# A change to a kernel

A Trainium2 kernel in Tile for eight cores. Each change is traced through the code before it is run; then its result is given, and at the end why.

## The reference

~~~python
import jax, jax.numpy as jnp
from jax import lax
import numpy as np
D_MODEL = 2048
BATCH = 1
SEQ = 1024
DEPTH = 1
D_MIX = D_MODEL
RWKV_W = D_MIX // 2
HGRN_W = D_MIX - RWKV_W
RWKV_HEAD = 64
RWKV_HEADS = RWKV_W // RWKV_HEAD
HGRN_EXPAND = 128
HGRN_HEADS = HGRN_W // HGRN_EXPAND
HGRN_DV = HGRN_W // HGRN_HEADS
DECAY_LORA = 96
A_LORA = 96
CHUNK = 64
NORM_EPS = 1e-6
LNX_EPS = 64e-5
N_RWKV_COLS = 4 * RWKV_W + DECAY_LORA + A_LORA
N_HGRN_COLS = 4 * HGRN_W
N_IN = N_RWKV_COLS + N_HGRN_COLS
kernel_name = "hymba_rwkv7_hgrn2_layer"
def rmsnorm(x, g, eps=NORM_EPS):
    xf = x.astype(jnp.float32)
    y = xf * lax.rsqrt(jnp.mean(xf * xf, axis=-1, keepdims=True) + eps)
    return (y * g.astype(jnp.float32)).astype(x.dtype)
def token_shift(p):
    return jnp.pad(p[:, :-1], ((0, 0), (1, 0), (0, 0)))
def rwkv7_mix(pr, mu, w0, w2, a0, a2, k_k, k_a, r_k, lnx_w, lnx_b):
    B, T, _ = pr.shape
    H, N = RWKV_HEADS, RWKV_HEAD
    pm = pr + mu * (token_shift(pr) - pr)
    idx = np.cumsum([RWKV_W, RWKV_W, RWKV_W, RWKV_W, DECAY_LORA])
    r, k, v, gate, wd, ad = jnp.split(pm, idx, axis=-1)
    w_log = -jax.nn.softplus(-(w0 + jnp.tanh(wd) @ w2)) - 0.5
    decay = jnp.exp(-jnp.exp(w_log))
    a = jax.nn.sigmoid(a0 + ad @ a2)
    kk = (k * k_k).reshape(B, T, H, N)
    kk = kk / jnp.maximum(jnp.linalg.norm(kk, axis=-1, keepdims=True), 1e-12)
    k = k * (1.0 + (a - 1.0) * k_a)
    hs = lambda z: z.reshape(B, T, H, N)
    r4, k4, v4, d4, a4 = hs(r), hs(k), hs(v), hs(decay), hs(a)
    avec = -kk
    bvec = kk * a4
    def step(S, inp):
        rt, wt, kt, vt, at, bt = inp
        Sa = jnp.einsum('bhvk,bhk->bhv', S, at)
        S = S * wt[:, :, None, :] + Sa[..., None] * bt[:, :, None, :] + vt[..., None] * kt[:, :, None, :]
        y = jnp.einsum('bhvk,bhk->bhv', S, rt)
        return S, y
    tm = lambda z: jnp.transpose(z, (1, 0, 2, 3))
    S0 = jnp.zeros((B, H, N, N), jnp.float32)
    _, y = lax.scan(step, S0, (tm(r4), tm(d4), tm(k4), tm(v4), tm(avec), tm(bvec)))
    y = jnp.transpose(y, (1, 0, 2, 3))
    mean = jnp.mean(y, axis=-1, keepdims=True)
    var = jnp.mean(jnp.square(y - mean), axis=-1, keepdims=True)
    y = (y - mean) * lax.rsqrt(var + LNX_EPS)
    y = y.reshape(B, T, RWKV_W) * lnx_w + lnx_b
    bonus = jnp.sum(r4 * k4 * r_k, axis=-1, keepdims=True) * v4
    y = y + bonus.reshape(B, T, RWKV_W)
    return y * jax.nn.silu(gate)
def hgrn2_mix(ph, lb, norm_g):
    B, T, _ = ph.shape
    H, DK, DV, C = HGRN_HEADS, HGRN_EXPAND, HGRN_DV, CHUNK
    nC = T // C
    q, f_raw, i, gate = jnp.split(ph, 4, axis=-1)
    f = lb + (1.0 - lb) * jax.nn.sigmoid(f_raw)
    k = 1.0 - f
    logf = jnp.log(f)
    def chunked(z, d):
        return jnp.transpose(z.reshape(B, nC, C, H, d), (1, 0, 3, 2, 4))
    qc, kc, vc = chunked(q, DK), chunked(k, DK), chunked(i, DV)
    Gc = jnp.cumsum(chunked(logf, DK), axis=-2)
    causal = (jnp.arange(C)[:, None] >= jnp.arange(C)[None, :])[None, None, :, :, None]
    def step(S, inp):
        qt, kt, vt, Gt = inp
        G_last = Gt[:, :, -1, :]
        inter = jnp.einsum('bhtk,bhkv->bhtv', qt * jnp.exp(Gt), S)
        Dlt = Gt[:, :, :, None, :] - Gt[:, :, None, :, :]
        E = jnp.where(causal, jnp.exp(jnp.where(causal, Dlt, 0.0)), 0.0)
        A = jnp.einsum('bhtk,bhsk,bhtsk->bhts', qt, kt, E)
        intra = jnp.einsum('bhts,bhsv->bhtv', A, vt)
        kdec = kt * jnp.exp(G_last[:, :, None, :] - Gt)
        S = S * jnp.exp(G_last)[..., None] + jnp.einsum('bhsk,bhsv->bhkv', kdec, vt)
        return S, inter + intra
    S0 = jnp.zeros((B, H, DK, DV), jnp.float32)
    _, o = lax.scan(step, S0, (qc, kc, vc, Gc))
    o = jnp.transpose(o, (1, 0, 3, 2, 4)).reshape(B, T, H, DV)
    o = o * lax.rsqrt(jnp.mean(o * o, axis=-1, keepdims=True) + NORM_EPS)
    o = o.reshape(B, T, HGRN_W) * norm_g
    return o * jax.nn.silu(gate)
def setup_float32(seed: int = 0) -> dict:
    key = jax.random.key(0)
    ks = jax.random.split(key, 20)
    f32 = jnp.float32
    nrm = lambda k, s, sc: (jax.random.normal(k, s, f32) * sc)
    return {
        "x": nrm(ks[0], (BATCH, SEQ, D_MODEL), 1.0),
        "norm_g": 1.0 + nrm(ks[1], (DEPTH, D_MODEL), 0.02),
        "w_in": nrm(ks[2], (DEPTH, D_MODEL, N_IN), D_MODEL ** -0.5),
        "mu": jax.random.uniform(ks[3], (DEPTH, N_RWKV_COLS), f32, 0.0, 1.0),
        "w0": jax.random.uniform(ks[4], (DEPTH, RWKV_W), f32, -4.0, 0.0),
        "w2": nrm(ks[5], (DEPTH, DECAY_LORA, RWKV_W), 0.1),
        "a0": nrm(ks[6], (DEPTH, RWKV_W), 0.1),
        "a2": nrm(ks[7], (DEPTH, A_LORA, RWKV_W), 0.1),
        "k_k": 0.85 + nrm(ks[8], (DEPTH, RWKV_W), 0.02),
        "k_a": 1.0 + nrm(ks[9], (DEPTH, RWKV_W), 0.02),
        "r_k": nrm(ks[10], (DEPTH, RWKV_HEADS, RWKV_HEAD), 0.1),
        "lnx_w": 1.0 + nrm(ks[11], (DEPTH, RWKV_W), 0.02),
        "lnx_b": nrm(ks[12], (DEPTH, RWKV_W), 0.01),
        "hgrn_norm_g": 1.0 + nrm(ks[13], (DEPTH, HGRN_W), 0.02),
        "lb_param": nrm(ks[14], (DEPTH + 1, HGRN_W), 0.1),
        "w_out": nrm(ks[15], (DEPTH, D_MIX, D_MODEL), D_MIX ** -0.5),
        "final_g": 1.0 + nrm(ks[16], (D_MODEL,), 0.02),
    }
def reference_float32(x, norm_g, w_in, mu, w0, w2, a0, a2, k_k, k_a, r_k, lnx_w, lnx_b,
              hgrn_norm_g, lb_param, w_out, final_g):
    f32 = jnp.float32
    lbs = jnp.cumsum(jax.nn.softmax(lb_param.astype(f32), axis=0), axis=0)
    h = x
    for l in range(DEPTH):
        hn = rmsnorm(h, norm_g[l])
        p = (hn @ w_in[l]).astype(f32)
        pr, ph = p[..., :N_RWKV_COLS], p[..., N_RWKV_COLS:]
        y_r = rwkv7_mix(pr, mu[l].astype(f32), w0[l].astype(f32), w2[l].astype(f32),
                        a0[l].astype(f32), a2[l].astype(f32), k_k[l].astype(f32),
                        k_a[l].astype(f32), r_k[l].astype(f32), lnx_w[l].astype(f32),
                        lnx_b[l].astype(f32))
        y_h = hgrn2_mix(ph, lbs[l], hgrn_norm_g[l].astype(f32))
        y = jnp.concatenate([y_r, y_h], axis=-1).astype(h.dtype)
        h = h + y @ w_out[l]
    return rmsnorm(h, final_g)
_first_inputs = setup_float32
def setup_float32(seed=0):
    import zlib
    import numpy as np
    out = dict(_first_inputs(seed))
    spreads = {}
    factors = {'a0': 4.554,
     'k_k': 8.0,
     'k_a': 8.0,
     'lnx_w': 8.0,
     'lnx_b': 8.0,
     'hgrn_norm_g': 7.459,
     'final_g': 2.899}
    for name, (base, spread) in spreads.items():
        noise = np.random.default_rng([zlib.crc32(name.encode()), seed]).standard_normal(out[name].shape)
        drawn = base * np.exp(spread * noise) if base else spread * noise
        out[name] = __import__('jax').numpy.asarray(drawn.astype(out[name].dtype))
    for name, factor in factors.items():
        out[name] = (out[name] * factor).astype(out[name].dtype)
    return out
_narrow_inputs = setup_float32
def setup_float32(seed=0):
    out = dict(_narrow_inputs(seed))
    wider = {'k_k': 11.39,
     'k_a': 3.76,
     'lnx_w': 5.09,
     'lnx_b': 10.34,
     'hgrn_norm_g': 4.25,
     'final_g': 3.26}
    for name, times in wider.items():
        mean = out[name].mean()
        out[name] = (mean + times * (out[name] - mean)).astype(out[name].dtype)
    return out
_drawn_inputs = setup_float32
def setup_float32(seed=0):
    import zlib
    import numpy as np
    out = dict(_drawn_inputs(seed))
    spreads = {}
    factors = {}
    for name, (base, spread) in spreads.items():
        noise = np.random.default_rng([zlib.crc32(name.encode()), seed]).standard_normal(out[name].shape)
        drawn = base * np.exp(spread * noise) if base else spread * noise
        out[name] = __import__('jax').numpy.asarray(drawn.astype(out[name].dtype))
    for name, factor in factors.items():
        out[name] = (out[name] * factor).astype(out[name].dtype)
    return out
def setup_inputs():
    return {k: jnp.asarray(v).astype(jnp.bfloat16) for k, v in setup_float32(0).items()}
def reference(**inputs):
    out = reference_float32(**{k: v.astype(jnp.float32) for k, v in inputs.items()})
    return jax.tree.map(lambda v: v.astype(jnp.bfloat16), out)
~~~

## The kernel

This version passes the check below. Parts that the changes do not touch are left out, as marked.

~~~python
from contextlib import ExitStack
from concourse import mybir
import concourse.bass as bass
from concourse.libnrt import (
    PhysicalAddress,
    get_dma_mask_from_physical,
    logical_to_physical_core_id,
)
from concourse.kernels.custom_comms.mesh import (
    tile_mesh_allgather_device,
    tile_mesh_alltoall_device,
)
F32 = mybir.dt.float32
BF = mybir.dt.bfloat16
AF = mybir.ActivationFunctionType
OP = mybir.AluOpType
RG = [list(range(8))]
ALL = ("core_a", "core_b", "hbm")
RK_COLS = 4096 + 192
NORM_EPS = 1e-6
LNX_EPS = 64e-5
C_W = 0.6065306597126334
# ... lines 23 to 38 left out
def kernel(tc, ins, outs):
    nc = tc.nc
    V, A, G, T, S = nc.vector, nc.scalar, nc.gpsimd, nc.tensor, nc.sync
# ... lines 42 to 44 left out
    NS = mybir.DependencyInfo(mybir.DependencyClass.NoSync, mybir.DependencyReason.SCHED_ONLY)
    SY = mybir.DependencyInfo(mybir.DependencyClass.Sync, mybir.DependencyReason.DATA)
    with ExitStack() as es:
        cp = es.enter_context(tc.sbuf_pool(name="const", bufs=1))
        pp = es.enter_context(tc.psum_pool(name="psum", bufs=1))
        def C(shape, dt, name):
            return cp.tile(shape, dt, name=name)
        def H(shape, dt, name, bufs=1, tag=None):
            return hp.tile(shape, dt, name=name, tag=tag or name, bufs=bufs)
        def P(shape, dt, name, tag):
            return pp.tile(shape, dt, name=name, tag=tag, bufs=2)
# ... lines 56 to 59 left out
        def flat(t):
            return t[:].rearrange("p a b -> p (a b)")
# ... lines 62 to 77 left out
        def load_w(j, eng=S):
            base = j * 1024 if j < 4 else RK_COLS + (j - 4) * 1024
            return eng.dma_start(out=ws[j][:], in_=w_v[:, :, bass.ds(pid * 128 + base, 128)])
        wl_i = S.dma_start(out=wl, in_=w_lo)
        tc.add_manual_dep(wl_i.ins, xl_i.ins.name, NS, reason="the tokens first")
        ws1_i = load_w(1)
        tc.add_manual_dep(ws1_i.ins, wl_i.ins.name, NS, reason="in order")
# ... lines 85 to 94 left out
        def sel(ap, pattern, base, cm, op=OP.is_ge, fill=0.0):
            return G.affine_select(ap, ap, pattern, op, fill, base=base, channel_multiplier=cm)
        def grp(ap, g, lo, hi):
            ng = 128 // g
            n = ap.shape[1] // ng
            sel(ap, [[-g, ng], [0, n]], -lo, 1)
            return sel(ap, [[g, ng], [0, n]], hi - 1, -1)
# ... lines 102 to 129 left out
        for d_, s_ in ploads[5:]:
            ld = S.dma_start(out=d_, in_=s_)
            tc.add_manual_dep(ld.ins, ws1_i.ins.name, NS, reason="in order")
# ... lines 133 to 163 left out
        for kq in range(4):
# ... lines 165 to 175 left out
            tc.add_manual_dep(i_.ins, hn_i.ins.name, NS, reason="the first half goes first")
            hn1_i = i_
        hna_t = [cp.tile([128, 8256], BF, name=f"hna{h}") for h in range(2)]
        hna0 = hna_t[0][:, 0:8192].rearrange("p (g r k j) -> p g r k j", g=2, r=8, k=16)
        hna1 = hna_t[1][:, 0:8192].rearrange("p (r g k j) -> p r g k j", r=8, g=2, k=16)
        def gather(dst, src, stream):
            tile_mesh_allgather_device(tc, dst, src, "R P F -> S P R F", replica_groups=RG, stream=stream)
# ... lines 183 to 186 left out
        tc.add_manual_dep(pml_i.ins, pt_i.ins.name, NS, reason="the tokens first")
        i_ = V.tensor_copy(par[:, 32:34], pml[:])
        tc.add_manual_dep(i_.ins, hn_i.ins.name, NS, reason="the tokens first")
# ... lines 190 to 227 left out
        def full(name, v, dt=BF):
            t = C([128, 128], dt, name)
            i_ = G.memset(t[:], v)
            tc.add_manual_dep(i_.ins, lor_i.ins.name, SY, reason="the gathers go first")
            return t
# ... lines 233 to 241 left out
        LEVELS = (2, 4, 8, 16, 32, 64)
        m_p, p1b = {}, {}
        for m in LEVELS:
            m_p[m] = C([128, 64], BF, f"m_p{m}")
            i_ = G.memset(m_p[m][:], 1.0)
            tc.add_manual_dep(i_.ins, lor_i.ins.name, SY, reason="the gathers go first")
# ... lines 248 to 251 left out
            tc.add_manual_dep(i_.ins, lor_i.ins.name, NS, reason="the norm goes first")
# ... lines 253 to 266 left out
        for j in (0, 2, 5, 6, 4, 3, 7):
            ld = load_w(j)
            tc.add_manual_dep(ld.ins, lor_i.ins.name, SY, reason="the gathers go first")
        hn1_go = G.tensor_copy(hn[0:1, 1024:1025], hn[0:1, 1024:1025])
        tc.add_manual_dep(hn1_go.ins, ld.ins.name, SY, reason="the sections go first")
        gather(hna_t[1][:, 0:8192].rearrange("p (r f) -> p r f", r=8), hn[:, 1024:2048], 3)
        scr = C([1, 1], BF, "scr")
        hn1_in = G.tensor_copy(scr[:], hna_t[1][0:1, 0:1])
        m_h = {}
        for m in (8, 4):
            m_h[m] = C([128, 128], BF, f"m_h{m}")
            ms = G.memset(m_h[m][:], 0.0)
            if m == 8:
                tc.add_manual_dep(ms.ins, lor_i.ins.name, SY, reason="the gathers go first")
            else:
                tc.add_manual_dep(ms.ins, mask_i.ins.name, NS, reason="in order")
# ... lines 283 to 286 left out
        tc.add_manual_dep(ms.ins, mask_i.ins.name, NS, reason="in order")
        grp(m_d4[:], 4, 0, 4)
        sel(m_d4[:], [[1, 128]], 0, -1)
        def pc(i):
            return par[:, i : i + 1]
        def dc(i):
            return der[:, i : i + 1]
        def firsts(r0, r1, a0, a1, e0, e1):
            return lora[:, r0:r1, a0:a1, 1 + 33 * e0 : 2 + 33 * (e1 - 1) : 33]
        def lasts(r0, r1, e0, e1):
            return lora[:, r0:r1, :, 33 * e0 : 1 + 33 * (e1 - 1) : 33]
# ... lines 298 to 318 left out
        for a_ in phase_a:
            tc.add_manual_dep(pre6.ins, a_.ins.name, NS, reason="act table order")
        exps = []
        def act(*a, **k):
            i_ = A.activation(*a, **k)
            if a[2] in (AF.Exp, AF.Ln):
                exps.append(i_)
                tc.add_manual_dep(i_.ins, pre6.ins.name, NS, reason="act table order")
            return i_
        hp = es.enter_context(tc.sbuf_pool(name="half", bufs=1, reuse_waits="tile"))
        late = [
            (wo[:], ins["w_out"][0].rearrange("(k p) c -> p k c", p=128)),
            (xres[:], x[0].rearrange("(n t) d -> t n d", t=128)[:, :, bass.ds(pid * 256, 256)]),
            (fg[:], ins["final_g"][:].unsqueeze(0).to_broadcast([128, 256])),
        ]
        for d_, s_ in late:
            ld = S.dma_start(out=d_, in_=s_)
            tc.add_manual_dep(ld.ins, hn1_in.ins.name, SY, reason="the gathers go first")
# ... lines 337 to 343 left out
        def v4(ap):
            return ap.rearrange("p (b t) -> p b t", b=4)
        def proj(h, j):
            ps = P([128, 512], F32, "proj", "proj")
            if h == 0 and j == 1:
# ... lines 349 to 353 left out
                for i_ in pw_mm:
                    tc.add_manual_dep(i_.ins, mm_i.ins.name, NS, reason="the projection goes first")
# ... lines 356 to 360 left out
        def mixed(h, j):
# ... lines 362 to 369 left out
            if first and j != 1:
                tc.add_manual_dep(cp_i.ins, phase_a[-1].ins.name, NS, reason="lora first")
# ... lines 372 to 376 left out
        def sigm(o, z):
            e_ = H([128, 512], F32, "sg", 2)
            zc = H([128, 512], BF, "tmp", 2)
            V.tensor_scalar(zc[:], z[:], -40.0, None, OP.max)
            act(e_[:], zc[:], AF.Exp, scale=-1.0)
            act(e_[:], e_[:], AF.Ln, bias=1.0)
            act(o[:], e_[:], AF.Exp, scale=-1.0)
        def tokmajor(src, dst, tag):
            pt = P([128, 4, 128], BF, "ptk", tag)
            for b in range(4):
                T.transpose(pt[:, b, :], src[:, 128 * b : 128 * b + 128], ident[:])
            act(dst, pt[:], AF.Copy)
        def rwkv(h):
            R = {}
# ... lines 391 to 461 left out
            def hs(t, hd):
                return t[:, 4 * hd : 4 * hd + 4, :]
# ... lines 464 to 472 left out
                def hc(ap, q):
                    if len(ap.shape) == 3:
                        return ap.rearrange("p i (g q m) -> p i g q m", q=2, m=m)[:, :, :, q, :]
                    return ap.rearrange("p (g q m) -> p g q m", q=2, m=m)[:, :, q, :]
                def pgm(ap):
                    return ap.rearrange("p i (g m) -> p i g m", m=m)
# ... lines 479 to 514 left out
            for b in range(4):
                for hd in range(2):
                    sl = slice(64 * hd, 64 * hd + 64)
                    T.matmul(px[:, b, sl], lhsT=ak[:, 4 * hd + b, :], rhs=vx_t[:, b, sl], start=True, stop=True)
            act(xa[:, :, 0, :], px[:], AF.Copy)
            ua = H([128, 4, 2, 128], BF, "ua", 1, "tm")
            for bb in range(2):
                pu = P([128, 2, 2, 128], F32, "pu", "inv")
                for b2 in range(2):
                    for hd in range(2):
                        b, sl = 2 * bb + b2, slice(64 * hd, 64 * hd + 64)
                        T.matmul(pu[:, b2, :, sl], lhsT=tt[:, 4 * hd + b, :], rhs=xa[:, b, :, sl], start=True, stop=True)
                act(ua[:, 2 * bb : 2 * bb + 2], pu[:], AF.Copy)
            pm = P([128, 4, 128], F32, "pm", "inv")
# ... lines 529 to 534 left out
            for hd in range(2):
                sl = slice(64 * hd, 64 * hd + 64)
                V.tensor_tensor(mbd[sl, :, sl], pm[sl, :, sl], ident[sl, sl].unsqueeze(1).to_broadcast([64, 4, 64]), OP.add)
                V.tensor_tensor(nbd[sl, :, sl], pnn[sl, :, sl], wr[sl, 2, :].unsqueeze(2).to_broadcast([64, 4, 64]), OP.mult)
            pr = P([128, 4, 128], F32, "pr", "rg")
            for b in range(4):
                for hd in range(2):
                    sl = slice(64 * hd, 64 * hd + 64)
                    T.matmul(pr[sl, b, :], lhsT=ua[:, b, 1, sl], rhs=rb[:, 4 * hd + b, :], start=True, stop=True)
            rt = H([128, 4, 128], BF, "rt", 1, "e_c")
            V.tensor_tensor(rt[:], pr[:], v4(rh[:]), OP.add)
            py = P([128, 4, 128], F32, "py", "rg")
            for b in range(4):
                for hd in range(2):
                    sl = slice(64 * hd, 64 * hd + 64)
                    T.matmul(py[sl, b, :], lhsT=ua[:, b, 0, sl], rhs=rb[:, 4 * hd + b, :], start=b == 0, stop=False, skip_group_check=True)
                    T.matmul(py[sl, b, :], lhsT=vx_t[:, b, sl], rhs=rkm[:, 4 * hd + b, :], start=False, stop=False, skip_group_check=True)
            st = state["r"]
            if h == 1:
                st0_ = H([128, 128], BF, "st", 6)
                V.tensor_scalar(st0_[:], st[:], wr[:, 0, 0:1], None, OP.mult)
                st = st0_
            for b in range(4):
                if not (h == 1 and b == 3):
                    pst = P([128, 128], F32, "pst", "inv")
                    T.matmul(pst[:], lhsT=mbd[:, b, :], rhs=st[:], start=True, stop=True)
                    stn = H([128, 128], BF, "st", 6)
                    V.scalar_tensor_tensor(stn[:], pst[:], wr[:, 2, b : b + 1], nbd[:, b, :], OP.mult, OP.add)
                T.matmul(py[:, b, :], lhsT=st[:], rhs=rt[:, b, :], start=False, stop=b == 3, skip_group_check=True)
                st = stn
            state["r"] = st
            R["py"], R["bon"] = py, bon
            return R
        def group_norm(R):
            py, bon = R["py"], R["bon"]
            yb = H([128, 512], BF, "yb", 2, "tmp")
            act(yb[:], py[:].rearrange("p b t -> p (b t)"), AF.Copy)
            pc_ = P([128, 512], F32, "pc_", "rg")
            T.matmul(pc_[:], lhsT=cen[:], rhs=yb[:], start=True, stop=True)
            ysq = H([128, 512], BF, "tmp", 2)
            act(ysq[:], pc_[:], AF.Square)
            pv = P([128, 512], F32, "pv", "rg")
            T.matmul(pv[:], lhsT=bd64[:], rhs=ysq[:], start=True, stop=True)
            rv = H([128, 512], F32, "fr")
            act(rv[:], pv[:], AF.Ln, bias=cb[:, 1:2])
            act(rv[:], rv[:], AF.Exp, scale=-0.5)
            yn = H([128, 512], BF, "yn", 2)
            V.tensor_tensor(yn[:], pc_[:], rv[:], OP.mult)
            V.tensor_scalar(yn[:], yn[:], pc(11), pc(12), OP.mult, OP.add)
            V.tensor_tensor(yn[:], yn[:], bon[:], OP.add)
            return yn
        def gate_r(h):
            gx = mixed(h, 3)
            gs = H([128, 512], BF, "gs", 1, "e_n")
            sigm(gs, gx)
            return gx, gs
        def gate_h(h):
            pg = proj(h, 7)
            hg = H([128, 512], BF, "hgt", 1, "hq")
            act(hg[:], pg[:], AF.Copy)
            gh = H([128, 512], BF, "gh", 1, "e_p")
            sigm(gh, hg)
            return hg, gh
        def fill(am, mask, ps):
            V.copy_predicated(am[:], mask[:].bitcast(mybir.dt.uint16).unsqueeze(1).to_broadcast([128, 4, 128]), ps[:])
        def hgrn(h):
            pf = proj(h, 5)
            fe = H([128, 512], F32, "fe")
            act(fe[:], pf[:], AF.Relu, bias=cb[:, 3:4])
            act(fe[:], fe[:], AF.Exp, scale=-1.0, bias=cb[:, 3:4])
            fs_ = H([128, 512], F32, "f32b")
            act(fs_[:], fe[:], AF.Ln, bias=1.0)
            act(fs_[:], fs_[:], AF.Exp, scale=-1.0)
            hk = H([128, 512], BF, "hk")
            V.scalar_tensor_tensor(hk[:], fe[:], dc(13), fs_[:], OP.mult, OP.mult)
            act(fs_[:], fs_[:], AF.Ln, scale=dc(13), bias=dc(14))
            gg = H([128, 512], F32, "gg")
            V.tensor_tensor_scan(gg[:], scm2[:].rearrange("p b t -> p (b t)"), fs_[:], 0.0, OP.mult, OP.add)
            g4 = v4(gg[:])
            kd = H([128, 512], BF, "kd")
            for b in range(4):
                act(kd[:, 128 * b : 128 * b + 128], gg[:, 128 * b : 128 * b + 128], AF.Exp, scale=-1.0, bias=gg[:, 128 * b + 127 : 128 * b + 128])
            V.tensor_tensor(kd[:], kd[:], hk[:], OP.mult)
            kd_t = H([128, 4, 128], BF, "kd_t")
            tokmajor(kd, kd_t[:], "hg")
            egc = H([128, 4], F32, "egc")
            act(egc[:], g4[:, :, 127], AF.Exp)
            pi = proj(h, 6)
            hv = H([128, 512], BF, "hv")
            act(hv[:], pi[:], AF.Copy)
            hv_t = H([128, 4, 128], BF, "hv_t")
            tokmajor(hv, hv_t[:], "hg")
            pks = P([128, 4, 128], F32, "pks", "hg")
            for b in range(4):
                T.matmul(pks[:, b, :], lhsT=kd_t[:, b, :], rhs=hv_t[:, b, :], start=True, stop=True)
            hsb = H([128, 4, 128], BF, "hsb")
            V.tensor_copy(hsb[:, 0, :], hs_f[:])
            for b in range(4):
                if h == 0 or b < 3:
                    V.scalar_tensor_tensor(hs_f[:], hs_f[:], egc[:, b : b + 1], pks[:, b, :], OP.mult, OP.add)
                if b < 3:
                    G.tensor_copy(hsb[:, b + 1, :], hs_f[:])
            pqr = proj(h, 4)
            hq = H([128, 512], BF, "hq")
            act(hq[:], pqr[:], AF.Copy)
            q0 = H([128, 512], BF, "q0")
            act(q0[:], gg[:], AF.Exp)
            V.tensor_tensor(q0[:], q0[:], hq[:], OP.mult)
            pa1 = P([128, 4, 128], F32, "pa1", "hg")
            T.matmul(pa1[:], lhsT=zer[:], rhs=hq[:], start=True, stop=False, skip_group_check=True)
            for m in (64, 32, 16, 8, 4):
                ng = 512 // (2 * m)
                def sp(t, q):
                    return t[:].rearrange("p (g q m) -> p g q m", q=2, m=m)[:, :, q, :]
                dd = H([128, 512], F32, "dd", 3)
                gvw = gg[:].rearrange("p (g w) -> p g w", w=2 * m)
                G.tensor_tensor(
                    dd[:].rearrange("p (g w) -> p g w", w=2 * m), gvw, gvw[:, :, m - 1 : m].to_broadcast([128, ng, 2 * m]), OP.subtract
                )
                ee = H([128, 512], BF, "ee", 7)
                act(sp(ee, 0), sp(dd, 0), AF.Exp, scale=-1.0)
                act(sp(ee, 1), sp(dd, 1), AF.Exp)
                V.tensor_tensor(sp(ee, 0), sp(ee, 0), sp(hk, 0), OP.mult)
                V.tensor_tensor(sp(ee, 1), sp(ee, 1), sp(hq, 1), OP.mult)
                if m >= 16:
                    for b in range(4):
                        for g in range(64 // m):
                            o = 2 * m * g
                            T.matmul(
                                pa1[o : o + m, b, o + m : o + 2 * m],
                                lhsT=ee[:, 128 * b + o : 128 * b + o + m],
                                rhs=ee[:, 128 * b + o + m : 128 * b + o + 2 * m],
                                start=False, stop=(m == 16 and b == 3 and g == 3), skip_group_check=True,
                            )
                    if m == 16:
                        am = H([128, 4, 128], BF, "am")
                        act(am[:], pa1[:], AF.Copy)
                else:
                    pl_ = P([128, 4, 128], F32, "plv", "hg")
                    for b in range(4):
                        eb = ee[:, 128 * b : 128 * b + 128]
                        T.matmul(pl_[:, b, :], lhsT=eb, rhs=eb, start=True, stop=True)
                    fill(am, m_h[m], pl_)
            d4 = H([128, 512], F32, "dd", 3)
            gv4 = gg[:].rearrange("p (g w) -> p g w", w=4)
            G.tensor_tensor(d4[:].rearrange("p (g w) -> p g w", w=4), gv4, gv4[:, :, 1:2].to_broadcast([128, 128, 4]), OP.subtract)
            qd = H([128, 512], BF, "ee", 7)
            kdd = H([128, 512], BF, "ee", 7)
            act(qd[:], d4[:], AF.Exp)
            act(kdd[:], d4[:], AF.Exp, scale=-1.0)
            V.tensor_tensor(qd[:], qd[:], hq[:], OP.mult)
            V.tensor_tensor(kdd[:], kdd[:], hk[:], OP.mult)
            pd = P([128, 4, 128], F32, "plv", "hg")
            for b in range(4):
                sl = slice(128 * b, 128 * b + 128)
                T.matmul(pd[:, b, :], lhsT=kdd[:, sl], rhs=qd[:, sl], start=True, stop=True)
            fill(am, m_d4, pd)
            po = P([128, 4, 128], F32, "po", "hg")
            for b in range(4):
                T.matmul(po[:, b, :], lhsT=hsb[:, b, :], rhs=q0[:, 128 * b : 128 * b + 128], start=True, stop=False)
                T.matmul(po[:, b, :], lhsT=hv_t[:, b, :], rhs=am[:, b, :], start=False, stop=True)
            osq = H([128, 512], BF, "osq", 7, "ee")
            act(osq[:], po[:].rearrange("p b t -> p (b t)"), AF.Square)
            pms = P([128, 512], F32, "pms", "hg")
            T.matmul(pms[:], lhsT=on128[:], rhs=osq[:], start=True, stop=True)
            rm = H([128, 512], F32, "fe")
            act(rm[:], pms[:], AF.Ln, bias=cb[:, 2:3])
            act(rm[:], rm[:], AF.Exp, scale=-0.5)
            on = H([128, 512], BF, "on", 2)
            V.scalar_tensor_tensor(on[:], po[:].rearrange("p b t -> p (b t)"), pc(13), rm[:], OP.mult, OP.mult)
            return on
        yrt = {}
        for ty in range(2):
            yrt[0, ty, 0] = yr0[:, 4096 * ty : 4096 * ty + 4096].rearrange("p (r t) -> p r t", r=8)
        for (ty, u), j in (((0, 0), 1), ((0, 1), 0), ((1, 0), 2), ((1, 1), 5)):
            yrt[1, ty, u] = flat(ws[j]).rearrange("p (r t) -> p r t", r=8)
        def exchange(h, ty, y, g):
            V.tensor_tensor(y[:], y[:], g[0][:], OP.mult)
            V.tensor_tensor(y[:], y[:], g[1][:], OP.mult)
            if h == 0:
                gather(yrt[0, ty, 0], y[:], ty)
            else:
                for u in range(2):
                    gather(yrt[1, ty, u], y[:, 256 * u : 256 * u + 256], 4 + 2 * ty + u)
        last = {}
        def after(eng, i_):
            if eng in last:
                tc.add_manual_dep(i_.ins, last[eng].ins.name, NS, reason="order of the output stage")
            last[eng] = i_
        def part(n, ps, ty):
            for k in range(8 * ty, 8 * ty + 8):
                if n < 4:
                    l_ = yrt[0, ty, 0][:, k % 8, 128 * n : 128 * n + 128]
                else:
                    l_ = yrt[1, ty, (n - 4) // 2][:, k % 8, 128 * (n % 2) : 128 * (n % 2) + 128]
                i_ = T.matmul(ps, lhsT=l_, rhs=wo[:, k, :], start=k == 0, stop=k == 15)
                if n > 4 and k % 8 == 0:
                    tc.add_manual_dep(i_.ins, last["t"].ins.name, NS, reason="one piece after another")
            last["t"] = i_
        opp = {}
        def first_type(n):
            opp[n] = P([128, 256], F32, "oproj", "inv" if n in (3, 6, 7) else "proj")
            part(n, opp[n], 0)
        def outproj(n):
            if n < 4:
                first_type(n)
            part(n, opp[n], 1)
            ob = H([128, 258], BF, "ob", 4)
            hs = H([128, 256], F32, "hs", 2)
            after("v", V.tensor_tensor(hs[:], opp[n][:], xres[:, n, :], OP.add))
            hsq = H([128, 256], BF, "hsq", 2)
            after("a", act(hsq[:], hs[:], AF.Square, accum_out=ob[:, 256:258].bitcast(F32)))
            after("v", V.tensor_tensor(ob[:, 0:256], hs[:], fg[:], OP.mult))
            obs[n] = ob[:]
        obs = {}
        oas = [hna_t[n // 4][:, 2064 * (n % 4) : 2064 * (n % 4) + 2064].rearrange("p (r c) -> p r c", r=8) for n in range(8)]
        def home(pieces, also=()):
            for n in pieces:
                V.memset(oas[n][:, :, 256:258], 0.0)
            if pieces[-1] == 7:
                for t in hna_t:
                    V.memset(t[:, 8192:8256], 0.0)
            return tc.collective(replica_groups=RG, shared_outs=[*also, *(oas[m] for m in pieces)], sems=len(pieces) + len(also), stream=("home", pieces[0]))
        def send_home(cc, all_, pieces):
            sems = [cc.sems[all_.index(m)] for m in pieces]
            for arm in tc.SwitchCoreId([mybir.EngineType.Pool]):
                r, node = arm.logical % 8, arm.node_id_4
                phys = [logical_to_physical_core_id(arm.logical - r + i, node) for i in range(8)]
                masks = [get_dma_mask_from_physical(p, phys[0]) for p in phys]
                dest = PhysicalAddress.from_phys(phys[0], node_id=node)
                for m, sem in zip(pieces, sems):
                    cc.remote_dma(
                        oas[m].bitcast(F32)[:, r, :], obs[m].bitcast(F32), remote_sem=sem,
                        dma_engine_mask=masks[r], pid=dest.pnc, routing_id=dest.rid,
                    )
                if r == 0:
                    for m, sem in zip(pieces, sems):
                        cc.wait_inc(sem, sum(k.bit_count() for k in masks), acquire=[oas[m].bitcast(F32)])
        srs = {}
        def stats(n):
            sr = srs[n] = H([128, 2], F32, "sr", 4)
            after("v", V.reduce_sum(sr[:, 0:1], oas[n][:, :, 256:258].bitcast(F32).rearrange("p r o -> p (r o)"), axis=mybir.AxisListType.X))
            after("a", act(sr[:, 1:2], sr[:, 0:1], AF.Ln, scale=1.0 / 2048, bias=cb[:, 2:3]))
            after("a", act(sr[:, 1:2], sr[:, 1:2], AF.Exp, scale=-0.5))
        def write(n):
            ov = oas[n][:, :, 0:256]
            after("v", V.tensor_scalar(ov, ov, srs[n][:, 1:2], None, OP.mult))
            return S.dma_start(out=out[0, 128 * n : 128 * n + 128, :].rearrange("t (r c) -> t r c", r=8), in_=ov)
        def last_gate():
            gz = H([128, 512], BF, "gs", 1, "e_n")
            for u in range(2):
                sl = slice(256 * u, 256 * u + 256)
                ps = P([128, 256], F32, "ph", "rg")
                for k in range(16):
                    T.matmul(ps[:], lhsT=ws[7][:, k, :], rhs=hna1[:, 4 * u : 4 * u + 4, :, k, :], start=k == 0, stop=k == 15)
                zc = H([128, 256], BF, "tmp", 2)
                V.tensor_scalar(zc[:], ps[:], -40.0, None, OP.max)
                e_ = H([128, 256], F32, "sg", 2)
                act(e_[:], zc[:], AF.Exp, scale=-1.0)
                act(e_[:], e_[:], AF.Ln, bias=1.0)
                act(e_[:], e_[:], AF.Exp, scale=-1.0)
                V.tensor_tensor(gz[:, sl], e_[:], ps[:], OP.mult)
            return gz
        R0 = rwkv(0)
        o0 = hgrn(0)
        exchange(0, 0, group_norm(R0), gate_r(0))
        exchange(0, 1, o0, gate_h(0))
        R1 = rwkv(1)
        o1 = hgrn(1)
        exchange(1, 0, group_norm(R1), gate_r(1))
        outproj(0)
        outproj(1)
        with home([0, 1]) as cc:
            send_home(cc, [0, 1], [0, 1])
        gz = last_gate()
        stats(0)
        write(0)
        late = [2, 3, 4, 5, 6, 7]
        with home(late, [yrt[1, 1, 0], yrt[1, 1, 1]]) as cc:
            for u in range(2):
                sl = slice(256 * u, 256 * u + 256)
                after("v", V.tensor_tensor(o1[:, sl], o1[:, sl], gz[:, sl], OP.mult))
                inc = cc.remote_dma_broadcast_einops(yrt[1, 1, u], o1[:, sl], remote_sem=cc.sems[6 + u], repeat="R P F -> S P R F")
                cc.wait_inc(cc.sems[6 + u], inc, acquire=[yrt[1, 1, u]])
            outproj(2)
            outproj(3)
            send_home(cc, late, [2, 3])
            stats(1)
            write(1)
            for n in (4, 5):
                first_type(n)
            outproj(4)
            outproj(5)
            send_home(cc, late, [4, 5])
            for n in (2, 3):
                stats(n)
                write(n)
            for n in (6, 7):
                first_type(n)
            outproj(6)
            stats(4)
            write(4)
            outproj(7)
            send_home(cc, late, [6, 7])
        for n in range(5, 8):
            stats(n)
            write(n)
~~~

## The check

Each version is built for the chip and then run in the instruction-level simulator with its race detector on. The run must end, and the outputs must be finite and agree with the reference within bounds. A version can fail by a data race, a semaphore race, a deadlock, NaN or inf, wrong values, a read of memory that it has not written, or a refusal by the build. The simulator fills memory that was never written with NaN and refuses most reads of bytes that still belong to an earlier tile. Tile gives a tile its slot at its first write; tiles of one tag take their slots in the order in which the code first writes them, while other ready work may be reordered; a deadlock over slots is found when the kernel is built. The race detector takes semaphore waits and drains, with what follows from them, as order. Queue order serves between TensorE's matmuls and transposes, except in the row-tile case below; on another engine it does not order a compute instruction's write after an earlier compute instruction's read, whatever the distance. It also counts as data races, when nothing orders them, two engines on one PSUM bank and 32-partition quadrant, reads included; two matmuls from different row tiles of one tiling mode into one bank and quadrant; and two Pool instructions in which different Q7 cores both read or both write the same 16 partitions, the cores being counted from each operand's start partition. A wait on an engine's compute instruction covers its earlier compute instructions. Most reads of SBUF or PSUM bytes last written under another tensor's name are refused, padding included.

## Change 1, to the kernel above

~~~diff
--- before.py
+++ after.py
@@ -751,9 +751,8 @@
         def home(pieces, also=()):
             for n in pieces:
                 V.memset(oas[n][:, :, 256:258], 0.0)
-            if pieces[-1] == 7:
-                for t in hna_t:
-                    V.memset(t[:, 8192:8256], 0.0)
+            if pieces[-1] % 4 == 3:
+                V.memset(hna_t[pieces[-1] // 4][:, 8192:8256], 0.0)
             return tc.collective(replica_groups=RG, shared_outs=[*also, *(oas[m] for m in pieces)], sems=len(pieces) + len(also), stream=("home", pieces[0]))
         def send_home(cc, all_, pieces):
             sems = [cc.sems[all_.index(m)] for m in pieces]
@@ -804,38 +803,42 @@
         exchange(1, 0, group_norm(R1), gate_r(1))
         outproj(0)
         outproj(1)
-        with home([0, 1]) as cc:
-            send_home(cc, [0, 1], [0, 1])
-        gz = last_gate()
-        stats(0)
-        write(0)
-        late = [2, 3, 4, 5, 6, 7]
-        with home(late, [yrt[1, 1, 0], yrt[1, 1, 1]]) as cc:
+        early = [0, 1, 2, 3]
+        with home(early, [yrt[1, 1, 0], yrt[1, 1, 1]]) as cc:
+            send_home(cc, early, [0, 1])
+            gz = last_gate()
+            stats(0)
+            write(0)
             for u in range(2):
                 sl = slice(256 * u, 256 * u + 256)
                 after("v", V.tensor_tensor(o1[:, sl], o1[:, sl], gz[:, sl], OP.mult))
-                inc = cc.remote_dma_broadcast_einops(yrt[1, 1, u], o1[:, sl], remote_sem=cc.sems[6 + u], repeat="R P F -> S P R F")
-                cc.wait_inc(cc.sems[6 + u], inc, acquire=[yrt[1, 1, u]])
+                inc = cc.remote_dma_broadcast_einops(yrt[1, 1, u], o1[:, sl], remote_sem=cc.sems[4 + u], repeat="R P F -> S P R F")
+                cc.wait_inc(cc.sems[4 + u], inc, acquire=[yrt[1, 1, u]])
+            stats(1)
             outproj(2)
+            write(1)
             outproj(3)
-            send_home(cc, late, [2, 3])
-            stats(1)
-            write(1)
+            send_home(cc, early, [2, 3])
+        late = [4, 5, 6, 7]
+        with home(late) as cc:
             for n in (4, 5):
                 first_type(n)
             outproj(4)
             outproj(5)
             send_home(cc, late, [4, 5])
-            for n in (2, 3):
-                stats(n)
-                write(n)
             for n in (6, 7):
                 first_type(n)
+            stats(2)
+            stats(3)
+            write(2)
             outproj(6)
-            stats(4)
-            write(4)
             outproj(7)
             send_home(cc, late, [6, 7])
-        for n in range(5, 8):
+        write(3)
+        stats(4)
+        stats(5)
+        write(4)
+        write(5)
+        for n in range(6, 8):
             stats(n)
             write(n)
~~~

### Trace

1. The hunks, in order.
 - `home`: the tail memset is conditioned on `pieces[-1] % 4 == 3` and touches only `hna_t[pieces[-1] // 4][:, 8192:8256]`.
 - Collectives: `home([0, 1])` plus `home([2..7], yrt[1,1,*])` becomes `home([0..3], yrt[1,1,*])` plus `home([4..7])`. Semaphore indices `6 + u` become `4 + u`; `also` is empty in the second.
 - `last_gate`, `stats(0)` and `write(0)` move inside the first collective. `stats(1)` moves ahead of `outproj(2)`, and `write(1)` ahead of `outproj(3)`.
 - `stats(2)`, `stats(3)` and `write(2)` move after `first_type(6)` and `first_type(7)`. `write(3)`, `stats(4)`, `stats(5)`, `write(4)` and `write(5)` move behind the second collective. Tags touched by the order: `sr`, `ob`, `hs`, `hsq`, `inv`, `proj`.

2. Tail memset. Piece n lies in `hna_t[n // 4]` at columns 2064*(n%4) to 2064*(n%4)+2064. Pieces 3 and 7 cover 6192..8256, so only they reach 8192..8256. For `early`, `pieces[-1]` is 3: 3 % 4 == 3, index 0, so `hna_t[0]` is cleared. For `late`, 7 % 4 == 3, index 1, so `hna_t[1]` is cleared. Could the second memset wipe data of piece 3 that has already arrived? It no longer touches `hna_t[0]`, so it cannot. Each tail is cleared ahead of the collective that announces its piece, and both are cleared exactly once. The stat columns `256:258` of all eight pieces are also cleared, four per call.

3. Semaphore counts. `early`: `len(pieces) + len(also)` = 4 + 2 = 6. `all_.index(m)` gives 0, 1 for the first send and 2, 3 for the second; the broadcasts use `cc.sems[4 + u]`, that is 4 and 5. All six are distinct and in range. `late`: 4 + 0 = 4; pieces 4, 5 take 0, 1 and pieces 6, 7 take 2, 3. Each is waited once, `cc.wait_inc(sem, ...)` under `r == 0` for pieces and `cc.wait_inc(cc.sems[4 + u], inc, ...)` for broadcasts. Streams are `("home", 0)` and `("home", 4)`, distinct from each other and from the gather streams. The total is 10, which equals the 2 + 8 before. No index is shared by two increments.

4. Buffers announced early. Could the first collective let peers overwrite something still in use, now that it announces `yrt[1,1,0]`, `yrt[1,1,1]` and pieces 2 and 3 before `last_gate`? `yrt[1,1,0]` is `ws[2]` and `yrt[1,1,1]` is `ws[5]`. `last_gate` reads `lhsT=ws[7][:, k, :]` and `hna1`, which is `hna_t[1]`. `ws[2]` belongs to section 2 of the rwkv half and `ws[5]` to `pf = proj(h, 5)`; both last uses are in `rwkv(1)` and `hgrn(1)`, written before. The bodies of `proj` and `mixed` are partly left out, but their section index j names the weight. Pieces 2 and 3 are in `hna_t[0]`, the first half's tokens, whose uses are the h=0 projections. Nothing in `last_gate` touches these.

5. Pieces 4..7 lie in `hna_t[1]`, which `last_gate` reads through `rhs=hna1[:, 4 * u : 4 * u + 4, :, k, :]`. If `home(late)` had been placed ahead of the gate, its memsets would destroy those tokens. It is entered after the first `with` closes, and `gz = last_gate()` is traced inside that first block. Tile therefore orders the memsets behind the matmul reads, and the ready signals behind the memsets.

6. Cross-core waiting. Per core the Pool work is: send 0 and 1; broadcasts u=0 and u=1 with their waits; send 2 and 3; then in the second collective send 4 and 5, send 6 and 7. The VectorE chain made by `after` is: outproj 0 and 1, the `stats(0)` reduce, the `write(0)` scale, two `o1` products, the `stats(1)` reduce, outproj 2, the write(1) scale, outproj 3. Does `stats(1)` wait for something behind it? It needs piece 1 from all cores, sent by `send_home(cc, early, [0, 1])`, which needs only `obs[0]` and `obs[1]` and the ready signals. Neither depends on `stats(1)`. The products need `gz`, which depends on TensorE and on ScalarE instructions that are not behind `stats(1)`. Broadcast u=0 needs its product and the ready signals. All cores run one order, so no cycle appears.

7. Second block. Chain: outproj 4, outproj 5, stats 2, stats 3, write 2, outproj 6, outproj 7, then write 3, stats 4, stats 5, write 4, write 5, and so on. `stats(2)` and `stats(3)` need pieces 2 and 3, sent and waited in the first collective. `outproj(4)` reads `yrt[1, 1, 0]` and `outproj(5)` the same; 6 and 7 read `yrt[1, 1, 1]`. Both were acquired in the first collective. Pieces 4 and 5 are sent before anything waits for them in `stats(4)`. On ScalarE the chain has the matching order: Square 4 and 5, Ln/Exp 2 and 3, Square 6 and 7, Ln/Exp 4. It closes without a cycle.

8. Slots. `sr` has 4: pieces 0..3 fill them; `stats(4)` needs the slot of 0, released by `write(0)`; `stats(5)` that of 1, released by `write(1)`; `stats(6)` that of 2 by `write(2)`; `stats(7)` that of 3 by `write(3)`. Every releasing line comes earlier in the code. `write(3)` comes well before `stats(7)`.
 `ob` has 4: outproj 4..7 take the slots of 0..3, whose sends are in the closed first collective.
 `hs` and `hsq` have 2 and are used within one outproj each, in order 0 to 7.

9. PSUM tags. `proj` gets 0, 1, 2, 4, 5 in that order on two slots: 4 needs the slot of 1, and 5 that of 2, both consumed by an earlier `V.tensor_tensor(hs[:], opp[n][:], ...)`. `inv` gets 3, 6, 7; 7 needs the slot of 3, read in `outproj(3)`. `first_type(6)` and `first_type(7)` precede outproj 6 and fit in two slots. `rg` holds the two `ph` tiles of `last_gate` as before. The TensorE edges `n > 4 and k % 8 == 0` point to instructions already traced.

10. Data in `oas`. `write(1)` scales `oas[1][:, :, 0:256]` in place after the `stats(1)` reduce of columns 256..258; the columns are disjoint, and the DMA reads after the scale. Could `send_home(cc, early, [2, 3])` disturb piece 1? Piece 2 starts at 4128, where piece 1 ends. A piece written late, such as `write(3)` behind the second collective, reads bytes no other collective targets, since late pieces are in `hna_t[1]`. Every n from 0 to 7 gets one `stats` and one `write`, and `srs[n]` is set before its `write`.

11. Operands and tiles. No instruction of a new kind is added and no tile grows; the memset is on VectorE into SBUF with 64 bf16 columns, as each was before. The Trainium skill's page on DMA advises one semaphore per in-flight transfer; step 3 shows one for each piece and each broadcast.

12. Weighing. The candidates were a clobbered `hna_t[1]`, a mismatched semaphore index and a cycle over `sr` slots or remote waits; none is supported by the lines. The riskiest new access is a peer's write into `ws[2]`, `ws[5]` or pieces 2 and 3, announced ahead of `last_gate`. It is closed by `lhsT=ws[7][:, k, :]` with `hna1`, which share no bytes with them. The remaining doubt is how the collective treats mixed piece sends and broadcasts with the sends first, which the printed lines do not show to matter. The forecast is a pass.

Verdict before the run: it passes the check (chance of passing: 85 in 100).

### Result

The version passed the check.

## Why change 1 passed

A near version gave wrong values:

~~~text
AssertionError: relative error 6.563996e-02 > 2e-2
assert 0.06563995878928555 < 0.02
~~~

From that version to this one:

~~~diff
--- before.py
+++ after.py
@@ -752,7 +752,6 @@
             for n in pieces:
                 V.memset(oas[n][:, :, 256:258], 0.0)
-            if pieces[-1] == 7:
-                for t in hna_t:
-                    V.memset(t[:, 8192:8256], 0.0)
+            if pieces[-1] % 4 == 3:
+                V.memset(hna_t[pieces[-1] // 4][:, 8192:8256], 0.0)
             return tc.collective(replica_groups=RG, shared_outs=[*also, *(oas[m] for m in pieces)], sems=len(pieces) + len(also), stream=("home", pieces[0]))
         def send_home(cc, all_, pieces):
~~~

The riskiest point is the tail memset. Piece 3 fills columns 6192 to 8256 of `hna_t[0]`; its chunk r = 7 starts at 7998, so 8192:8256 holds that chunk's data columns 194 to 255 (62 of them) and its statistic columns 256:258. `early` brings piece 3 home before `home(late)` is traced. The lines that keep it right are `if pieces[-1] % 4 == 3:` and `hna_t[pieces[-1] // 4]`: each tail is cleared by the call that announces its piece, ahead of its arrival.

The near version kept `for t in hna_t:` under `pieces[-1] == 7`, so `home(late)` also cleared the tail of `hna_t[0]`. `acquire=[oas[m].bitcast(F32)]` makes later reads and writes on the receiving core wait for the count, also past the join of the `SwitchCoreId` arms, so the memset ran after the data landed, without a race, and ahead of `stats(3)` and `write(3)`. 62 of 2048 columns in 128 of 1024 rows become zero, about 0.06 in relative error, and one of eight sums of squares is lost. Together that is about 0.066, in keeping with the printed 0.0656. The kernel before the change was protected because `home(late)` still announced piece 3 itself. The rule comes from the code's indices and the settled meaning of `acquire`.

On a chip. No chip run of this version is shown, and a pass in the simulator leaves that open.

The trace in hindsight. The forecast was right. Step 2 decided it: it asked whether the second memset could wipe an arrived piece 3 and closed that with the index.

Step 1 says that `stats(5)` and `write(5)` move behind the second collective; they already stood there, in `for n in range(5, 8):`.

Step 3, "No index is shared by two increments": eight cores add to each piece's semaphore and to each broadcast's.

Step 6, "broadcasts u=0 and u=1 with their waits" as Pool work: by default `cc.wait_inc` executes nothing and holds no engine; later accesses of the acquired buffers wait.

Step 12 ranks a peer's early write as riskiest and, of the two token buffers, names only "a clobbered `hna_t[1]`" as a candidate; the near run shows the tail of `hna_t[0]` was the tight spot.

Step 4 rests partly on left-out `proj` and `mixed`. The pass settles, in this check, the doubt about piece sends that come ahead of the broadcasts in one collective; the kernel before the change already mixed them, with the broadcasts first.

To carry over. When pieces are regrouped into different collectives, recompute which bytes each collective's preparatory memset clears, and check that none belongs to a piece an earlier collective has already delivered and that is still to be read.
